# A change to a kernel

A Trainium2 kernel in raw Bass. Each change is traced through the code before it is run; then its result is given, and at the end why.

## The inputs

From the reference program:

~~~python
D_MODEL = 1024
BATCH = 1
SEQ = 256
DEPTH = 1
N_Q_HEADS = 8
N_KV_HEADS = 2
HEAD_DIM = 64
WINDOW = 128
ATTN_BLOCK = WINDOW
ROPE_THETA = 10000.0
MLSTM_HEADS = 4
MLSTM_HEAD_DIM = 128
MLSTM_CHUNK = 64
CONV_WIDTH = 4
D_FF = -(-8 * D_MODEL // (3 * 256)) * 256
NORM_EPS = 1e-6
ATTN_Q_WIDTH = N_Q_HEADS * HEAD_DIM
ATTN_KV_WIDTH = N_KV_HEADS * HEAD_DIM
MLSTM_WIDTH = MLSTM_HEADS * MLSTM_HEAD_DIM
IN_SPLIT_SIZES = (ATTN_Q_WIDTH, ATTN_KV_WIDTH, ATTN_KV_WIDTH,
                  MLSTM_WIDTH, MLSTM_WIDTH, MLSTM_WIDTH, MLSTM_WIDTH,
                  MLSTM_HEADS, MLSTM_HEADS, D_MODEL, D_MODEL)
IN_WIDTH = sum(IN_SPLIT_SIZES)
MIX_A = D_MODEL // 2
MIX_B = D_MODEL - MIX_A
CHUNK = 128
A_GROUPS = 4
A_GROUP_DIM = MIX_A // A_GROUPS
B_HEAD_DIM = 64
B_HEADS = MIX_B // B_HEAD_DIM
LORA_W = 64
LORA_A = 64
LORA_G = 160
RWKV_COLS = 3 * MIX_B + LORA_W + LORA_A + LORA_G
IN_COLS = 2 * MIX_A + RWKV_COLS
ALPHA = (2 * DEPTH) ** 0.25
BETA = (8 * DEPTH) ** -0.25
def setup_inputs(seed=0):
    out = dict(first_inputs(seed))
    for name, value in second_inputs(seed + 1).items():
        if name != "x":
            out[name + "_2"] = value
    return out
def setup_inputs(seed=0):
    import zlib
    import numpy as np
    out = dict(_drawn_inputs(seed))
    spreads = {}
    factors = {'conv_b': 8.0,
     'attn_sinks': 8.0,
     'mlstm_norm_w': 3.187,
     'g_post_ffn': 2.826,
     'emb_ln_b_2': 2.793,
     'b_ada_2': 4.908,
     'sg_ln_g_2': 29.749,
     'sg_ln_b_2': 64.0,
     'b_s_2': 6.971,
     'w_up_2': 8.0,
     'a0_2': 8.0,
     'a_up_2': 2.899,
     'k_k_2': 23.105,
     'k_a_2': 7.474,
     'r_k_2': 2.978,
     'lnx_g_2': 27.967,
     'lnx_b_2': 64.0,
     'ln1_b_2': 2.819,
     'ln2_b_2': 2.906}
    for name, (base, spread) in spreads.items():
        noise = np.random.default_rng([zlib.crc32(name.encode()), seed]).standard_normal(out[name].shape)
        drawn = base * np.exp(spread * noise) if base else spread * noise
        out[name] = __import__('jax').numpy.asarray(drawn.astype(out[name].dtype))
    for name, factor in factors.items():
        out[name] = (out[name] * factor).astype(out[name].dtype)
    return out
~~~

## The kernel

This version passes the check below. Parts that the changes do not touch are left out, as marked.

~~~python
import math
import numpy as np
import concourse.bass as bass
from concourse import mybir
from contextlib import ExitStack
S = 256
D = 1024
P = 128
MT = S // P
KT = D // P
FF = 2816
FT = FF // P
HQ, HG, DH = 8, 2, 64
# ... lines 14 to 22 stand in the diff
GN_EPS = 64e-5
ALPHA = 2 ** 0.25
TWO_PI_1 = 6.28125
# ... lines 26 to 32 left out
for _name, _n in (("ident", 128), ("attn", 256), ("chunk_t", 128), ("ws", 128), ("ar", 128), ("low", 64),
                  ("b8", 64), ("o8", 64), ("o16", 64), ("o32", 64), ("eye2", 64), ("pairs", 128),
# ... lines 35 to 38 left out
def constants():
# ... lines 40 to 62 left out
    put("pairs", p // L == f // L)
# ... lines 64 to 71 left out
ROWS1 = (("g_pre_mix", 8), ("g_pre_ffn", 8), ("conv_w", 32), ("conv_b", 8))
ROWS2 = (("mu_shift_2", 15), ("w0_2", 4), ("a0_2", 4), ("k_k_2", 4), ("k_a_2", 4),
         ("r_k_2", 4), ("lnx_g_2", 4), ("lnx_b_2", 4), ("b_s_2", 4))
def first_rows(rows):
    at, out = 0, {}
    for name, n in rows:
        out[name] = (at, at + n)
        at += n
    return out, at
def stream():
    head = ["c0", "c1", "c2", "c3", "o_if", "qm", "km", "c4", "vm", "c5", "qa", "c6", "kva", "c7", "g0", "c8", "g1",
            "c9", "g2", "g3", "ba0", "ba1", "bm0", "bm1", "wo0", "wo1"]
    first = [x for j in range(FT // 2) for x in ([f"ff{j}"] + ([f"c{10 + j // 2}"] if j % 2 else []))]
    first += [x for i in range(FT // 2) for x in ([f"dA{i}"] + ([f"c{15 + i // 3}"] if i in (1, 4, 7) else []))]
# ... lines 86 to 92 stand in the diff
ITEMS = stream()
def build(nc, A, out):
    fp = mybir.dt.float32
# ... lines 96 to 99 left out
    with ctx:
        sems = {}
        def sem(name):
            if name not in sems:
                sems[name] = ctx.enter_context(nc.semaphore(name))
            return sems[name]
# ... lines 106 to 112 left out
        def rounded(name, at, shape):
            return nc.alloc_sbuf_tensor_at(name, [P] + shape, fr, offset=arena_at + 4 * at)
        hh = rounded("hh", ARENA, [KT, S])
        hl = rounded("hl", ARENA + 2048, [KT, S])
        raw = sb("raw", [P, RAW, SLOT])
        whi = ctx.enter_context(nc.sbuf_tensor("whi", [P, HL, SLOT], fr))
        wlo = ctx.enter_context(nc.sbuf_tensor("wlo", [P, HL, SLOT], fr))
        acc = sb("acc", [P, 2, 512])
        xt = sb("xt", [P, MT, D])
        xn = sb("xn", [P, MT * D])
        bc = sb("bc", [P, 4, D])
        bcs = sb("bcs", [P, 3, 512])
        bsm = sb("bsm", [P, 16])
        gg = sb("gg", [P, D])
        cst = sb("cst", [P, CONST_N])
        vraw = hreg[:, 0:256].rearrange("p (i n) -> p i n", i=2)
        v1, n1 = first_rows(ROWS1)
        v2, n2 = first_rows(ROWS2)
# ... lines 131 to 134 left out
        cc = sb("cc", [P, 2, 8])
# ... lines 136 to 141 left out
        def region(at, n):
            assert at + n <= ARENA, (at, n)
            return arena[:, at:at + n]
# ... lines 145 to 168 left out
        wT = bc[:, 2, :].rearrange("p (h m n) -> p h m n", h=HM, m=MT)
        sw = bc[:, 3, :].rearrange("p (h m n) -> p h m n", h=HM, m=MT)
# ... lines 171 to 177 left out
        ffh, ffl = rounded("ffh", 0, [FT, S]), rounded("ffl", FT * S, [FT, S])
        sil = region(2 * FT * S, 2 * 512).rearrange("p (b n) -> p b n", b=2)
        ffp = region(2 * FT * S + 1024, 2 * 512).rearrange("p (b n) -> p b n", b=2)
# ... lines 181 to 187 left out
        tmp = [take(1024).rearrange("p (j n) -> p j n", j=4) for _ in range(7)]
# ... lines 189 to 194 left out
        xs = bc[:, 2, 512:768].rearrange("p (j n) -> p j n", j=4)
        us = bc[:, 2, 768:1024].rearrange("p (j n) -> p j n", j=4)
# ... lines 197 to 204 left out
        lup = bc[:, 0, 0:512]
        gu0 = bc[:, 0, 512:1024]
        gu1 = bc[:, 1, 0:512]
        wsr = bc[:, 1, 512:1024].rearrange("p (g n) -> p g n", g=4)
        wsT = bc[:, 2, 0:512].rearrange("p (g n) -> p g n", g=4)
        gmT = bc[:, 3, :].rearrange("p (j n) -> p j n", j=4)
# ... lines 211 to 213 left out
        def wsrc(w, r0, nk, c0, n):
            return w[0, r0:r0 + nk * P, c0:c0 + n].rearrange("(k p) n -> p k n", p=P)
        def cut(buf, i, nk, n):
            return buf[:, i, 0:nk * n].rearrange("p (k n) -> p k n", k=nk)
        IN1 = {"o_if": (2304, 520), "qm": (768, 512), "km": (1280, 512), "vm": (1792, 512), "qa": (0, 512),
               "kva": (512, 256), "g0": (2824, 512), "g1": (3336, 512), "g2": (3848, 512), "g3": (4360, 512)}
        IN2 = {"pu": (0, 512), "pv": (512, 512), "r": (1024, 512), "k": (1536, 512), "v": (2048, 512),
               "lora": (2560, 288)}
# ... lines 222 to 269 stand in the diff
        POOL_ITEMS = ["pu", "ff0", "gf0"]
        counts = {"dve": 0, "pool": 0}
        ready = []
        for name, *_ in order:
            who = "pool" if name in POOL_ITEMS else "dve"
            counts[who] += 1
            ready.append((who, counts[who]))
        of_split = {o[6]: b for b, o in enumerate(order) if o[6] is not None}
        def piece_place(a):
# ... lines 279 to 285 left out
                return bank[2 * (a % 2)], a - 1 if a == 17 else 0
            if a in (18, 19):
                return bank[a - 12], 0
# ... lines 289 to 318 stand in the diff
        @block.sync
        def _(sp):
            sp.dma_start(xt[:, :, :], A["x"][0].rearrange("(m p) n -> p m n", p=P)).then_inc(sem("x_in"), 16)
            for b, (_, _, nk, width, parts, _, _) in enumerate(order):
                if b >= RAW:
                    who, count = ready[b - RAW]
                    sp.wait_ge(sem(f"{who}_blocks"), count)
                for src, a, z in parts:
                    sp.dma_start(cut(raw, b % RAW, nk, width)[:, :, a:z], src).then_inc(sem(f"raw{b % RAW}_in"), 16)
# ... lines 328 to 332 left out
        def _(pool):
# ... lines 334 to 341 left out
            def start_piece(a):
                i, c0 = PIECES[a]
                if a >= 2:
                    pool.wait_ge(sem("piece_done"), a - 1)
                pool.memset(acc[:, a % 2, :], 0.0).then_inc(sem("acc_zero"), 1)
                pool.wait_ge(sem("acc_zero"), a + 1)
                pool.dma_start(acc[0:1, a % 2, :], (A["b_ada"], A["b_ada_2"])[i][0:1, c0:c0 + 512])\
                    .then_inc(sem(f"acc{a % 2}_started"), 16)
            def spread(dst, src, s):
                pool.dma_start(dst, src.partition_broadcast(P)).then_inc(s, 16)
            def prepare(name):
                if name[0] == "c" and int(name[1:]) >= 1:
                    a = int(name[1:])
                    for x in ([] if a == 21 else [22, 23] if a == 22 else [a + 1] if a < 23 else []):
                        start_piece(x)
                if name in POOL_ITEMS:
# ... lines 358 to 376 stand in the diff
            pool.dma_start(lup[0:64, :], A["w_up_2"][0]).then_inc(sem("lora_in"), 16)
            pool.dma_start(lup[64:128, :], A["a_up_2"][0]).then_inc(sem("lora_in"), 16)
            pool.dma_start(gu0, A["g_up_2"][0, 0:128, :]).then_inc(sem("lora_in"), 16)
            pool.dma_start(gu1[96:128, :], A["g_up_2"][0, 128:160, :]).then_inc(sem("lora_in"), 16)
            pool.dma_start(wsr, A["w_s_2"][0].rearrange("g t s -> t g s")).then_inc(sem("ws_in"), 16)
            pool.memset(praw[:, :, 0:1], 0.0).then_inc(sem("pads2"), 1)
            pool.wait_ge(sem("h_ready"), 6)
            pool.memset(ms, 0.0).then_inc(sem("pads2"), 1)
            pool.memset(reset, 1.0).then_inc(sem("pads2"), 1)
            pool.wait_ge(sem("pads2"), 3)
            pool.memset(reset.rearrange("p (q n) -> p q n", q=16)[:, :, 0:1], 0.0).then_inc(sem("pads2"), 1)
# ... lines 388 to 397 stand in the diff
            a = A[name]
            if name == "conv_w":
                return a[0].rearrange("j (t p) -> (j t) p", p=P)
            if name == "b_s_2":
                return a[0]
            if name == "r_k_2":
                return a[0].rearrange("(t h) n -> t (h n)", h=2)
            return a[0].rearrange("(t p) -> t p", p=P)
        @block.scalar
        def _(act):
# ... lines 408 to 412 left out
            def item(name):
                pair, _, z = place[name]
                act.wait_ge(sem("blocks_done"), z)
                return bank[2 * (pair % 2)], bank[2 * (pair % 2) + 1]
# ... lines 417 to 435 stand in the diff
                    act.wait_ge(sem(f"raw{b % RAW}_in"), count)
                    if g >= HL:
                        act.wait_ge(sem("blocks_done"), g - HL + 1)
                    act.activation(whi[:, g % HL, 0:nk * width], raw[:, b % RAW, 0:nk * width], ACT.Copy)\
# ... lines 440 to 452 left out
            def branch_gates(n):
                for h, b in enumerate(item(f"g{n}")):
# ... lines 455 to 458 left out
            for m in range(MT):
                act.activation(xn[:, m * D:(m + 1) * D], xt[:, m, :], ACT.Square,
# ... lines 461 to 467 stand in the diff
            split("qm")
            b0, b1 = item("o_if")
            act.activation(osig[:, 0, :], b0[:, :], ACT.Sigmoid).then_inc(sem("osig_ready"), 1)
            freed("o_if", act.activation(osig[:, 1, :], b1[:, :], ACT.Sigmoid))
            split("km")
            act.wait_ge(sem("angles"), 1)
            act.activation(cossin, rsc[:, 1], ACT.Sin).then_inc(sem("cossin_ready"), 1)
            for t0, name, nxt in ((0, "qm", "vm"), (4, "km", None)):
                for h, b in enumerate(item(name)):
# ... lines 477 to 483 left out
                if nxt:
                    split(nxt)
# ... lines 486 to 493 left out
            for m, b in enumerate(item("vm")):
                ins = act.activation(vaug[:, m, :, 0:128], b[:, :].rearrange("p (h n) -> p h n", h=HM), ACT.Copy)
                ins.then_inc(sem("v_ready"), 1) if m == 0 else freed("vm", ins)
            split("qa")
            split("kva")
# ... lines 499 to 507 left out
            split("g0")
# ... lines 509 to 513 left out
            split("g1")
            branch_gates(0)
            split("g2")
            branch_gates(1)
            split("g3")
# ... lines 519 to 533 left out
            split("ba0")
            split("ba1")
# ... lines 536 to 555 left out
            split("bm0")
            split("bm1")
# ... lines 558 to 561 left out
            split("wo0")
            split("wo1")
# ... lines 564 to 574 left out
            split("ff0")
# ... lines 576 to 582 left out
            def feed_forward(letter, down, n):
                for j in range(FT // 2):
                    if j + 1 < FT // 2:
                        split(f"{letter}{j + 1}")
                    g, _ = item(f"{letter}{j}")
                    q = n * (FT // 2) + j
# ... lines 589 to 594 left out
                for i in range(FT // 2):
                    split(f"{down}{i}")
            feed_forward("ff", "dA", 0)
            act.wait_ge(sem("blocks_done"), place["dA10"][2])
# ... lines 599 to 604 left out
            split("pu")
            std(5, 126, 128)
            scale_h(2)
            for name, dst, nxt in (("pu", gu, "pv"), ("pv", gv, "r")):
                split(nxt)
                act.wait_ge(sem("h_ready"), 6)
                for m, b in enumerate(item(name)):
# ... lines 612 to 616 left out
            for t0, name, nxt in ((0, "r", "k"), (4, "k", "v"), (8, "v", "lora")):
                split(nxt)
                for h, b in enumerate(item(name)):
# ... lines 620 to 622 left out
            b0, b1 = item("lora")
            act.activation(praw[:, 12:14, 1:257], b0[:, :].rearrange("p (t n) -> p t n", t=2), ACT.Copy)\
               .then_inc(sem("praw_ready"), 1)
            freed("lora", act.activation(praw[:, 14, 1:257], b1[:, 0:256], ACT.Copy))
# ... lines 627 to 634 left out
            for n, (dst, off) in enumerate(((lw, "w0_2"), (av, "a0_2"))):
# ... lines 636 to 652 left out
            for n, dst in enumerate((btok, ktok, vtok)):
# ... lines 654 to 668 left out
            split("wo2")
# ... lines 670 to 673 left out
            split("wo3")
            split("gf0")
# ... lines 676 to 680 left out
        def _(dve):
# ... lines 682 to 686 left out
            def item(name):
                pair, _, z = place[name]
                dve.wait_ge(sem("blocks_done"), z)
                return bank[2 * (pair % 2)], bank[2 * (pair % 2) + 1]
            def freed(name, ins):
                ins.then_inc(sem(f"pair{place[name][0] % 2}_free"), 1)
# ... lines 693 to 700 stand in the diff
            def rms_rows(n):
                dve.wait_ge(sem("squares"), 2 * n + 2)
# ... lines 703 to 705 left out
            def pair_wait(name):
                dve.wait_ge(sem(f"pair{place[name][0] % 2}_free"), place[name][0] // 2 + 1)
            def collect_piece(a, gpost=None):
                i, c0 = PIECES[a]
                dve.wait_ge(sem("piece_done"), a + 1)
                b0, _ = piece_place(a)
                if a in GATES:
                    dst = gg[:, c0 % 1024:c0 % 1024 + 512]
                    ins = dve.tensor_copy(dst, b0[:, :]) if gpost is None else \
                        TT(dst, b0[:, :], gpost[:, c0 % 1024:c0 % 1024 + 512], ALU.mult)
                else:
                    ins = dve.tensor_copy(modT[:, i, c0 // P:c0 // P + 4], b0[:, 0:4])
                ins.then_inc(sem("piece_used"), 1)
                dve.wait_ge(sem("piece_used"), a + 1)
            def gains(u, g):
                i, c0 = u // 2, (32 if u % 2 else 8)
                sc = modT[:, i, c0:c0 + 8]
# ... lines 723 to 726 left out
            def scale_h(u):
# ... lines 728 to 733 left out
                for n in range(2):
                    t = slice(4 * n, 4 * n + 4)
                    dve.wait_ge(sem("hh_ready"), 2 * u + n + 1)
                    TT(hl[:, t, :], hx[:, t, :], hh[:, t, :].bitcast(fp), ALU.subtract).then_inc(sem("h_ready"), 1)
            prepare("c0")
            for i, (dst, n) in enumerate(((v1T, n1), (v2T, n2))):
# ... lines 740 to 749 left out
            collect_piece(3)
            gains(0, v1T[:, v1["g_pre_mix"][0]:v1["g_pre_mix"][1]])
# ... lines 752 to 758 stand in the diff
            for m in range(MT):
                for f in range(2):
# ... lines 761 to 767 left out
            for piece in (TWO_PI_1, TWO_PI_2, TWO_PI_3):
                a2, r2 = (v.rearrange("p m f c -> p (m f c)") for v in (ang, red))
                step(STT(a2, r2, -piece, a2, ALU.mult, ALU.add))
# ... lines 771 to 777 stand in the diff
            dve.wait_ge(sem("osig_ready"), 1)
            dve.wait_ge(sem(f"pair{place['o_if'][0] % 2}_free"), place["o_if"][0] // 2 + 1)
# ... lines 780 to 791 stand in the diff
                else:
                    dve.wait_ge(sem(f"pair{place[name][0] % 2}_free"), place[name][0] // 2 + 1)
# ... lines 794 to 796 left out
                for j in range(1, 4):
                    step(STT(qk[:, t, :], conv_in[:, t, j:j + 256], w(j), qk[:, t, :], ALU.mult, ALU.add))
# ... lines 799 to 805 stand in the diff
                return rows[0:4, i, :].rearrange("p (c n) -> p c n", c=NCH)
            dve.wait_ge(sem("log_ready"), 1)
# ... lines 808 to 829 left out
            prepare("kva")
# ... lines 831 to 843 left out
            for m, b in enumerate(item("qa")):
# ... lines 845 to 857 left out
                    step(TT(q4[:, g, :, 0, :], fa[:, g, :, 0, :], fb[:, g, :, 1, :], ALU.subtract))
                    step(TT(q4[:, g, :, 1, :], fa[:, g, :, 1, :], fb[:, g, :, 0, :], ALU.add))
# ... lines 860 to 866 stand in the diff
                dve.nop().then_inc(sem("qr_ready"), 1)
                step(dve.tensor_copy(va[:, m, :], b[:, 128:256]))
                dve.nop().then_inc(sem("va_ready"), 1)
            dve.nop().then_inc(sem(f"pair{place['kva'][0] % 2}_free"), 1)
# ... lines 871 to 877 stand in the diff
            step(dve.tensor_copy(st[:, 64:96], bank[7][:, 0:32]))
            step(dve.tensor_copy(st[:, 96:112], bank[7][:, 32:48]))
# ... lines 880 to 884 left out
                            C("chunk_t").unsqueeze(1).to_broadcast([P, MT, P]), ALU.add))
            dve.nop().then_inc(sem("arg_ready"), 1)
# ... lines 887 to 893 stand in the diff
                TT(kw[:, m, :, :], bank[4 + m][:, :].rearrange("p (h n) -> p h n", h=HM), bcast(wk, 128), ALU.mult)\
                    .then_inc(sem("kw_ready"), 1)
# ... lines 896 to 902 left out
            collect_piece(9, bc[:, 0, :])
# ... lines 904 to 916 left out
            sink = bsm[:, 8:16]
# ... lines 918 to 989 left out
            for n in range(4):
                dve.wait_ge(sem(f"pair{place[f'g{n}'][0] % 2}_free"), place[f"g{n}"][0] // 2 + 1)
            prepare("bm0")
            for n in range(2):
                if n:
                    prepare("bm1")
                for h, b in enumerate(item(f"ba{n}")):
# ... lines 997 to 999 left out
                dve.nop().then_inc(sem(f"pair{place[f'ba{n}'][0] % 2}_free"), 1)
            for n in range(2):
                for h, b in enumerate(item(f"bm{n}")):
# ... lines 1003 to 1005 left out
                dve.nop().then_inc(sem(f"pair{place[f'bm{n}'][0] % 2}_free"), 1)
# ... lines 1007 to 1012 left out
            def post_rms(n, banks, free, squares):
# ... lines 1014 to 1026 left out
                for name in free:
                    dve.nop().then_inc(sem(f"pair{place[name][0] % 2}_free"), 1)
# ... lines 1029 to 1034 left out
            dve.wait_ge(sem("std_ready"), 3)
            for m in range(MT):
                TS(xn[:, m * D:(m + 1) * D], xt[:, m, :], st[:, 4 + m:5 + m], None, ALU.mult)\
# ... lines 1038 to 1049 stand in the diff
                    _, up = item(name)
                    dve.wait_ge(sem("sil_ready"), q + 1)
                    if j >= 2:
# ... lines 1053 to 1055 left out
                    dve.nop().then_inc(sem(f"pair{place[name][0] % 2}_free"), 1)
# ... lines 1057 to 1060 left out
                    at = names.index(name) + 1
                    while names[at][0] == "c":
                        a = int(names[at][1:])
                        collect_piece(a, gpost if a in GATES else None)
                        at += 1
                for i in range(FT // 2):
# ... lines 1067 to 1073 stand in the diff
            feed_forward("ff", "dA", 0, 10, bc[:, 1, :])
            dve.wait_ge(sem("blocks_done"), place["dA10"][2])
            post_rms(1, [(bank[4], bank[5]), (bank[6], bank[7])], (), 4)
            def layer_norm(n, g, b):
# ... lines 1078 to 1085 left out
                dve.wait_ge(sem("std_ready"), n)
                for m in range(MT):
                    step(TS(xt[:, m, :], xt[:, m, :], mv[:, m, 0:1], st[:, 126 + m:127 + m], ALU.subtract, ALU.mult))
# ... lines 1089 to 1095 stand in the diff
            scale_h(2)
            prepare("pv")
            dve.wait_ge(sem("ws_turned"), 1)
# ... lines 1099 to 1112 left out
            dve.wait_ge(sem("gstd_ready"), 1)
            for m in range(MT):
                step(TS(gv[:, m, :], gv[:, m, :], mv[:, m, 0:1], st[:, 132 + m:133 + m], ALU.subtract, ALU.mult))
# ... lines 1116 to 1125 stand in the diff
            pair_wait("pu")
            prepare("lora")
            for m in range(MT):
                dve.wait_ge(sem("sg_done"), m + 1)
                for g in range(4):
                    c0 = v2["b_s_2"][0] + g
                    step(STT(gu[:, m, 128 * g:128 * g + 128], bank[4 + m][:, 128 * g:128 * g + 128],
                             v2T[:, c0:c0 + 1], gu[:, m, 128 * g:128 * g + 128], ALU.add, ALU.mult))
# ... lines 1134 to 1150 left out
            for name in ("r", "k", "v", "lora"):
# ... lines 1152 to 1156 left out
            def col(name, j):
                c0 = v2[name][0] + j
                return v2T[:, c0:c0 + 1]
# ... lines 1160 to 1207 left out
            for n, dst in enumerate((gB, gK)):
# ... lines 1209 to 1242 left out
            for lvl, name in enumerate(("o16", "o32", None)):
# ... lines 1244 to 1293 left out
            prepare("wo3")
            w0, w1 = item("wo2"), item("wo3")
            post_ln([(w0[0], w1[0]), (w0[1], w1[1])])
# ... lines 1297 to 1303 stand in the diff
            feed_forward("gf", "dB", 1, 22, None)
            dve.wait_ge(sem("blocks_done"), place["dB10"][2])
            post_ln([(bank[4], bank[5]), (bank[6], bank[7])])
            for m in layer_norm(7, bc[:, 2, :], bc[:, 3, :]):
                dve.nop().then_inc(sem("y_out"), 1)
        @block.tensor
        def _(pe):
            mm = nc.tensor.matmul
            tr = nc.tensor.transpose
            def start_item(name):
                pair, _, _ = place[name]
                if pair >= 2:
                    pe.wait_ge(sem(f"pair{pair % 2}_free"), pair // 2)
                return bank[2 * (pair % 2)], bank[2 * (pair % 2) + 1]
            def weights(g):
                b = of_split[g]
                _, i, nk, width, _, _, _ = order[b]
                who, count = ready[b]
                pe.wait_ge(sem(f"{who}_blocks"), count)
                return i, nk, cut(whi, g % HL, nk, width), cut(wlo, g % HL, nk, width)
            def piece(a):
# ... lines 1325 to 1331 stand in the diff
                else:
                    for t in range(4):
                        last = mm(b0[:, t:t + 1], acc[:, a % 2, t * P:(t + 1) * P], C("ones")[:, 0:1],
                                  start=True, stop=True)
                last.then_inc(sem("piece_done"), 1)
            def tokens_out(name, n, src, extra=None, half_ready=None):
                banks = start_item(name)
                xh, xl = src
                _, g0, g1 = place[name]
# ... lines 1341 to 1347 stand in the diff
                            t = slice(m * P, (m + 1) * P)
                            for k in range(nk):
                                kk_ = nk * i + k
                                first, end = g == g0 and k == 0, g == g1 - 1 and k == nk - 1
                                c = slice(c0, c0 + cn)
                                mm(dsts[m], xh[:, kk_, t], wh[:, k, c], start=first, stop=False)
                                mm(dsts[m], xh[:, kk_, t], wl[:, k, c], start=False, stop=False)
                                last = mm(dsts[m], xl[:, kk_, t], wh[:, k, c], start=False, stop=end)
                    last.then_inc(sem("blocks_done"), 1)
            def features_out(name, cols, src, half_ready=None):
                banks = start_item(name)
                xh, xl = src
                _, g0, g1 = place[name]
# ... lines 1361 to 1367 stand in the diff
                        for k in range(nk):
                            kk_ = nk * i + k
                            first = g == g0 and k == 0 and t == in_bank[0]
                            end = g == g1 - 1 and k == nk - 1 and t == in_bank[-1]
                            c = slice(c0, c0 + P)
                            mm(o, wh[:, k, c], xh[:, kk_, :], start=first, stop=False)
                            mm(o, wh[:, k, c], xl[:, kk_, :], start=False, stop=False)
                            last = mm(o, wl[:, k, c], xh[:, kk_, :], start=False, stop=end)
# ... lines 1376 to 1381 left out
                                  src(m)[:, k * P:(k + 1) * P], ident)
                        if k % 2 and m == MT - 1:
                            last.then_inc(sem("hx_turned"), 1)
# ... lines 1385 to 1393 stand in the diff
                piece(a)
            tokens_out("o_if", 512, modulated, extra=512, half_ready=0)
            features_out("qm", four, modulated)
# ... lines 1397 to 1403 left out
            piece(4)
            tokens_out("vm", 512, modulated)
            piece(5)
            tokens_out("qa", 512, modulated)
            piece(6)
            tokens_out("kva", 256, modulated)
            piece(7)
            pe.wait_ge(sem("rows_exp"), 4)
            for m in range(MT):
                for q, r in enumerate((0, 4, 5, 6)):
# ... lines 1414 to 1424 left out
            piece(8)
# ... lines 1426 to 1441 left out
            pe.wait_ge(sem(f"pair{place['vm'][0] % 2}_free"), place["vm"][0] // 2 + 1)
# ... lines 1443 to 1445 left out
            piece(9)
# ... lines 1447 to 1469 left out
            def scores(m, h, b, at, n):
                g, i = h // 4, h % 4
                half = slice(64 * g, 64 * g + 64)
                return mm(b[:, at:at + n], qT[half, i, m * P:(m + 1) * P], kT[half, S - n if m else 0:S if m else n],
# ... lines 1474 to 1548 left out
            pe.wait_ge(sem("merged_ready"), 2)
            tokens_out("wo0", 512, merged)
# ... lines 1551 to 1568 stand in the diff
                            for c in range(2):
                                o, cs = bank[4 + 2 * m + c][:, :], slice(512 * c, 512 * c + 512)
                                mm(o, ffh[:, t, x], wh[:, k, cs], start=(t == 0), stop=False)
# ... lines 1572 to 1579 stand in the diff
            tokens_out("pv", 512, modulated)
            pe.wait_ge(sem("ws_in"), 16)
# ... lines 1582 to 1585 left out
            piece(18)
            features_out("k", four, modulated)
            piece(19)
            features_out("v", four, modulated)
            features_out("lora", [0, P, 288 - P], modulated)
# ... lines 1591 to 1605 left out
            for n, half in enumerate((slice(0, 64), slice(64, 128))):
# ... lines 1607 to 1639 left out
            for j in range(4):
                last = mm(bank[6 + j // 2][:, 256 * (j % 2):256 * (j % 2) + 256], C("pairs"), dtmp[:, j, :],
# ... lines 1642 to 1651 left out
            for n, src in enumerate((bT, kTt, pm[:, 8:12, :])):
# ... lines 1653 to 1661 left out
            for n, src in enumerate((bT, kTt)):
# ... lines 1663 to 1677 left out
            def product(n, lhsT, rhs, ready):
                for h in range(2):
                    pe.wait_ge(sem("inv_ready"), ready + h)
# ... lines 1681 to 1707 left out
            for c in range(NCH):
                if c:
                    pe.wait_ge(sem("m_ready"), c)
                for q, _, j, r in each(4 * c, 4 * c + 4):
# ... lines 1712 to 1715 left out
                for q, _, j, r in each(4 * c, 4 * c + 4):
# ... lines 1717 to 1719 left out
                if c < NCH - 1:
                    for q, _, j, r in each(4 * c, 4 * c + 4):
# ... lines 1722 to 1726 left out
                for q, _, j, r in each(4 * c, 4 * c + 4):
# ... lines 1728 to 1733 left out
            for j in range(4):
                last = mm(bank[4 + j // 2][:, 256 * (j % 2):256 * (j % 2) + 256], C("pairs"), yT[:, j, :],
# ... lines 1736 to 1742 left out
            piece(20)
            piece(21)
# ... lines 1745 to 1749 left out
_INS = ["x", "c", "positions", "w_ada", "b_ada", "g_pre_mix", "g_post_mix", "w_in", "b_if", "conv_w", "conv_b",
        "attn_sinks", "mlstm_norm_w", "w_branch_attn", "w_branch_mlstm", "w_out", "g_pre_ffn", "g_post_ffn",
        "w_ffn_gate", "w_ffn_up", "w_ffn_down", "c_2", "emb_ln_g_2", "emb_ln_b_2", "w_ada_2", "b_ada_2", "w_in_2",
        "mu_shift_2", "sg_ln_g_2", "sg_ln_b_2", "w_s_2", "b_s_2", "w0_2", "w_up_2", "a0_2", "a_up_2", "g_up_2",
        "k_k_2", "k_a_2", "r_k_2", "lnx_g_2", "lnx_b_2", "w_out_2", "ln1_g_2", "ln1_b_2", "w_ffn_in_2",
        "w_ffn_out_2", "ln2_g_2", "ln2_b_2"]
# ... lines 1756 to 1771 left out
~~~

## The check

Each version is built for the chip and then run in the instruction-level simulator with its race detector on. The run must end, and the outputs must be finite and agree with the reference within bounds. A version can fail by a data race, a semaphore race, a deadlock, NaN or inf, wrong values, a read of memory that it has not written, or a refusal by the build. The simulator fills memory that was never written with NaN and refuses most reads of bytes that still belong to an earlier tile. The race detector takes semaphore waits and drains, with what follows from them, as order. Queue order serves between TensorE's matmuls and transposes, except in the row-tile case below; on another engine it does not order a compute instruction's write after an earlier compute instruction's read, whatever the distance. It also counts as data races, when nothing orders them, two engines on one PSUM bank and 32-partition quadrant, reads included; two matmuls from different row tiles of one tiling mode into one bank and quadrant; and two Pool instructions in which different Q7 cores both read or both write the same 16 partitions, the cores being counted from each operand's start partition. A wait on an engine's compute instruction covers its earlier compute instructions. Most reads of SBUF or PSUM bytes last written under another tensor's name are refused, padding included.

## Change 1, to the kernel above

~~~diff
--- before.py
+++ after.py
@@ -14,9 +14,9 @@
 HM, DM = 4, 128
 L = 64
 NCH = S // L
-SLOT = 4 * 520
-RAW = 3
-HL = 2
+SLOT = 2 * 520
+RAW = 6
+HL = 4
 NEG = -1e30
 EPS = 1e-6
 LN_EPS = 1e-5
@@ -86,7 +86,7 @@
     middle = ["pu", "pv", "r", "c18", "k", "c19", "v", "lora", "c20", "c21", "wo2", "wo3"]
     second = [x for j in range(FT // 2) for x in ([f"gf{j}"] + ([f"c{18 + j}"] if j in (4, 5) else []))]
     second += [f"dB{i}" for i in range(FT // 2)]
-    return [(n, 1 if n[0] in "bd" or n == "kva" else 2) for n in head + first + middle + second]
+    return head + first + middle + second
 PIECES = [(0, 512 * i) for i in (0, 1, 2, 3, 6, 7, 8, 9, 4, 5, 10, 11)] + \
          [(1, 512 * i) for i in (0, 1, 2, 3, 6, 7, 8, 9, 4, 5, 10, 11)]
 GATES = (8, 9, 10, 11, 20, 21, 22, 23)
@@ -222,48 +222,58 @@
         def sources(name):
             if name in IN1 or name in IN2:
                 w, (c0, n) = (A["w_in"], IN1[name]) if name in IN1 else (A["w_in_2"], IN2[name])
-                nk = 8 if name == "kva" else 4
+                nk = 4 if name == "kva" else 2
                 return [(nk, n, [(wsrc(w, P * k, nk, c0, n), 0, n)]) for k in range(0, 8, nk)]
             if name[0] == "c":
                 i, c0 = PIECES[int(name[1:])]
                 w = (A["w_ada"], A["w_ada_2"])[i][0, :, c0:c0 + 512].rearrange("(p k) n -> p k n", k=8)
-                return [(4, 512, [(w[:, k:k + 4, :], 0, 512)]) for k in (0, 4)]
+                return [(2, 512, [(w[:, k:k + 2, :], 0, 512)]) for k in range(0, 8, 2)]
             if name[0] == "b":
                 w = A["w_branch_attn"] if name[1] == "a" else A["w_branch_mlstm"]
-                return [(4, 512, [(wsrc(w, 0, 4, 512 * int(name[2]), 512), 0, 512)])]
+                return [(2, 512, [(wsrc(w, P * k, 2, 512 * int(name[2]), 512), 0, 512)]) for k in (0, 2)]
             if name[:2] == "wo":
                 n = int(name[2])
                 w = (A["w_out"], A["w_out_2"])[n // 2]
-                return [(4, 512, [(wsrc(w, P * k, 4, 512 * (n % 2), 512), 0, 512)]) for k in (0, 4)]
+                return [(2, 512, [(wsrc(w, P * k, 2, 512 * (n % 2), 512), 0, 512)]) for k in range(0, 8, 2)]
             if name[:2] == "ff":
                 c0 = 256 * int(name[2:])
-                return [(4, 512, [(wsrc(A["w_ffn_gate"], P * k, 4, c0, 256), 0, 256),
-                                  (wsrc(A["w_ffn_up"], P * k, 4, c0, 256), 256, 512)]) for k in (0, 4)]
+                return [(2, 512, [(wsrc(A["w_ffn_gate"], P * k, 2, c0, 256), 0, 256),
+                                  (wsrc(A["w_ffn_up"], P * k, 2, c0, 256), 256, 512)]) for k in range(0, 8, 2)]
             if name[:2] == "gf":
                 c0 = 256 * int(name[2:])
-                return [(4, 512, [(wsrc(A["w_ffn_in_2"], P * k, 4, c0, 256), 0, 256),
-                                  (wsrc(A["w_ffn_in_2"], P * k, 4, FF + c0, 256), 256, 512)]) for k in (0, 4)]
+                return [(2, 512, [(wsrc(A["w_ffn_in_2"], P * k, 2, c0, 256), 0, 256),
+                                  (wsrc(A["w_ffn_in_2"], P * k, 2, FF + c0, 256), 256, 512)]) for k in range(0, 8, 2)]
             w = A["w_ffn_down"] if name[1] == "A" else A["w_ffn_out_2"]
-            return [(2, 1024, [(wsrc(w, 2 * P * int(name[2:]), 2, 0, 1024), 0, 1024)])]
+            return [(1, 1024, [(wsrc(w, P * (2 * int(name[2:]) + k), 1, 0, 1024), 0, 1024)]) for k in (0, 1)]
         place, order, split_n, pairs = {}, [], 0, 0
         total = [0] * RAW
-        for name, n in ITEMS:
-            pair = None
+        def with_piece(name):
+            at = ITEMS.index(name) + 1
+            alone = name[0] == "c" or name == "lora" or at == len(ITEMS)
+            return None if alone or ITEMS[at][0] != "c" else ITEMS[at]
+        mixed = [with_piece(name) for name in ITEMS]
+        for name in ITEMS:
+            if name in mixed:
+                continue
+            own = [(name, i, x) for i, x in enumerate(sources(name))]
             if name[0] not in "cd":
-                pair = pairs
+                place[name] = (pairs, split_n, split_n + len(own))
                 pairs += 1
-            blocks = sources(name)
-            assert len(blocks) == n, name
-            first = split_n
-            for i, (nk, width, parts) in enumerate(blocks):
+            elif name[0] == "d":
+                place[name] = (None, split_n, split_n + len(own))
+            blocks = own
+            if with_piece(name):
+                other = [(with_piece(name), i, x) for i, x in enumerate(sources(with_piece(name)))]
+                n = min(len(own), len(other))
+                blocks = [b for two in zip(own, other) for b in two] + own[n:] + other[n:]
+            for what, i, (nk, width, parts) in blocks:
                 b = len(order)
                 total[b % RAW] += 16 * len(parts)
                 split = None
-                if name[0] != "c":
+                if what[0] != "c":
                     split = split_n
                     split_n += 1
-                order.append((name, i, nk, width, parts, total[b % RAW], split))
-            place[name] = (pair, first, split_n)
+                order.append((what, i, nk, width, parts, total[b % RAW], split))
         at_block = {}
         for b, o in enumerate(order):
             at_block.setdefault(o[0], []).append(b)
@@ -289,30 +299,31 @@
             return bank[4 + a % 2], a - 1 if 12 <= a < 15 else 0
         block = ctx.enter_context(nc.Block())
         def prepare_on(eng, me, name):
-            for b in at_block[name]:
-                _, i, nk, width, _, landed, g = order[b]
+            for b in sorted(at_block[name] + at_block.get(with_piece(name), [])):
+                what, i, nk, width, _, landed, g = order[b]
                 who, count = ready[b]
-                assert who == me, (who, me, name)
+                if who != me:
+                    continue
                 if g is not None:
                     eng.wait_ge(sem("hi_ready"), g + 1)
                     eng.tensor_tensor(wlo[:, g % HL, 0:nk * width], raw[:, b % RAW, 0:nk * width],
                                       whi[:, g % HL, 0:nk * width].bitcast(fp), ALU.subtract)\
                        .then_inc(sem(f"{me}_blocks"), 1)
                     continue
-                a = int(name[1:])
+                a = int(what[1:])
                 which = PIECES[a][0]
                 eng.wait_ge(sem(f"raw{b % RAW}_in"), landed)
                 if i == 0:
                     eng.wait_ge(sem(f"acc{a % 2}_started"), 16 * (a // 2 + 1))
-                    eng.wait_ge(sem("c_in"), 32)
+                    eng.wait_ge(sem("small_in"), 48)
                     if a >= 12:
                         eng.wait_ge(sem("cs_ready"), 1)
                 w = cut(raw, b % RAW, nk, width)
-                for k in range(4):
-                    n = 8 * a + 4 * i + k
+                for k in range(nk):
+                    n = 8 * a + nk * i + k
                     if n:
                         eng.wait_ge(sem("sums"), n)
-                    eng.scalar_tensor_tensor(acc[:, a % 2, :], w[:, k, :], cc[:, which, 4 * i + k:4 * i + k + 1],
+                    eng.scalar_tensor_tensor(acc[:, a % 2, :], w[:, k, :], cc[:, which, n % 8:n % 8 + 1],
                                              acc[:, a % 2, :], ALU.mult, ALU.add).then_inc(sem("sums"), 1)
                 eng.wait_ge(sem("sums"), n + 1)
                 eng.nop().then_inc(sem(f"{me}_blocks"), 1)
@@ -358,19 +369,19 @@
                     prepare_on(pool, "pool", name)
             for a in range(2):
                 start_piece(a)
-            spread(bsm[:, 0:8], A["b_if"][0], sem("spread1"))
-            spread(bsm[:, 8:16], A["attn_sinks"][0], sem("spread1"))
-            spread(bcs[:, 0, :], A["mlstm_norm_w"][0], sem("spread1"))
-            spread(bcs[:, 1, :], A["sg_ln_g_2"][0], sem("spread1"))
-            spread(bcs[:, 2, :], A["sg_ln_b_2"][0], sem("spread1"))
-            spread(bc[:, 0, :], A["g_post_mix"][0], sem("spread1"))
-            spread(bc[:, 1, :], A["g_post_ffn"][0], sem("spread1"))
-            names = [x for x, _ in ITEMS]
+            spread(bsm[:, 0:8], A["b_if"][0], sem("spreads"))
+            spread(bsm[:, 8:16], A["attn_sinks"][0], sem("spreads"))
+            spread(bcs[:, 0, :], A["mlstm_norm_w"][0], sem("spreads"))
+            spread(bcs[:, 1, :], A["sg_ln_g_2"][0], sem("spreads"))
+            spread(bcs[:, 2, :], A["sg_ln_b_2"][0], sem("spreads"))
+            spread(bc[:, 0, :], A["g_post_mix"][0], sem("spreads"))
+            spread(bc[:, 1, :], A["g_post_ffn"][0], sem("spreads"))
+            names = ITEMS
             for name in names[:names.index("ff1")]:
                 prepare(name)
             pool.wait_ge(sem("h_ready"), 4)
-            spread(bc[:, 2, :], A["emb_ln_g_2"], sem("spread2"))
-            spread(bc[:, 3, :], A["emb_ln_b_2"], sem("spread2"))
+            spread(bc[:, 2, :], A["emb_ln_g_2"], sem("spreads"))
+            spread(bc[:, 3, :], A["emb_ln_b_2"], sem("spreads"))
             for name in names[names.index("ff1"):names.index("pv")]:
                 prepare(name)
             pool.wait_ge(sem("emb_done"), 2)
@@ -388,10 +399,10 @@
             for name in names[names.index("pv"):names.index("wo2")]:
                 prepare(name)
             pool.wait_ge(sem("yb_ready"), 1)
-            spread(bc[:, 0, :], A["ln1_g_2"][0], sem("spread3"))
-            spread(bc[:, 1, :], A["ln1_b_2"][0], sem("spread3"))
-            spread(bc[:, 2, :], A["ln2_g_2"][0], sem("spread3"))
-            spread(bc[:, 3, :], A["ln2_b_2"][0], sem("spread3"))
+            spread(bc[:, 0, :], A["ln1_g_2"][0], sem("spreads"))
+            spread(bc[:, 1, :], A["ln1_b_2"][0], sem("spreads"))
+            spread(bc[:, 2, :], A["ln2_g_2"][0], sem("spreads"))
+            spread(bc[:, 3, :], A["ln2_b_2"][0], sem("spreads"))
             for name in names[names.index("wo2"):]:
                 prepare(name)
         def flat(name):
@@ -417,19 +428,19 @@
             def freed(name, ins):
                 ins.then_inc(sem(f"pair{place[name][0] % 2}_free"), 1)
             act.dma_start(cst[:, :], A["const"]).then_inc(sem("const_in"), 16)
-            act.dma_start(cc[:, 0, :], A["c"][0].rearrange("(p k) -> p k", k=8)).then_inc(sem("c_in"), 16)
-            act.dma_start(cc[:, 1, :], A["c_2"][0].rearrange("(p k) -> p k", k=8)).then_inc(sem("c_in"), 16)
+            act.dma_start(cc[:, 0, :], A["c"][0].rearrange("(p k) -> p k", k=8)).then_inc(sem("small_in"), 16)
+            act.dma_start(cc[:, 1, :], A["c_2"][0].rearrange("(p k) -> p k", k=8)).then_inc(sem("small_in"), 16)
             act.dma_start(posi[:, :], A["positions"][0].rearrange("(m p) -> p m", p=P),
-                          allow_slow_non_contiguous=True).then_inc(sem("pos_in"), 16)
+                          allow_slow_non_contiguous=True).then_inc(sem("small_in"), 48)
             for i, (tab, where) in enumerate(((ROWS1, v1), (ROWS2, v2))):
                 for name, n in tab:
                     a, b = where[name]
                     if name == "mu_shift_2":
                         act.dma_start(vraw[a:b - 1, i, :], A[name][0, 0:14 * P].rearrange("(t p) -> t p", p=P))\
-                           .then_inc(sem(f"vec{i}_in"), 16)
-                        act.dma_start(vraw[b - 1:b, i, :], A[name][:, 1824 - P:1824]).then_inc(sem(f"vec{i}_in"), 16)
+                           .then_inc(sem("vectors_in"), 16)
+                        act.dma_start(vraw[b - 1:b, i, :], A[name][:, 1824 - P:1824]).then_inc(sem("vectors_in"), 16)
                     else:
-                        act.dma_start(vraw[a:b, i, :], flat(name)).then_inc(sem(f"vec{i}_in"), 16)
+                        act.dma_start(vraw[a:b, i, :], flat(name)).then_inc(sem("vectors_in"), 16)
             def split(name):
                 for b in at_block[name]:
                     _, _, nk, width, _, count, g = order[b]
@@ -461,7 +472,7 @@
                                accum_out=st[:, m:m + 1]).then_inc(sem("squares"), 1)
             act.wait_ge(sem("var_ready"), 1)
             act.activation(st[:, 4:6], st[:, 2:4], ACT.Sqrt).then_inc(sem("std_ready"), 1)
-            act.wait_ge(sem("c_in"), 32)
+            act.wait_ge(sem("small_in"), 48)
             act.activation(cc[:, 1, :], cc[:, 1, :], ACT.Silu).then_inc(sem("cs_ready"), 1)
             scale_h(0)
             split("o_if")
@@ -693,8 +704,7 @@
             def bcast(ap, n):
                 return ap.unsqueeze(len(ap.shape)).to_broadcast(list(ap.shape) + [n])
             def prepare(name):
-                if name not in POOL_ITEMS:
-                    prepare_on(dve, "dve", name)
+                prepare_on(dve, "dve", name)
             TT = dve.tensor_tensor
             TS = dve.tensor_scalar
             STT = dve.scalar_tensor_tensor
@@ -752,7 +762,7 @@
             scale_h(0)
             prepare("o_if")
             prepare("qm")
-            dve.wait_ge(sem("pos_in"), 16)
+            dve.wait_ge(sem("small_in"), 48)
             dve.wait_ge(sem("const_in"), 16)
             step(dve.tensor_copy(st[:, 10:12], posi[:, :]))
             ang, red = rsc[:, 0], rsc[:, 1]
@@ -771,7 +781,7 @@
             step(TS(ang[:, :, 1, :], ang[:, :, 1, :], math.pi / 2, None, ALU.add))
             TS(red, ang, SIN_MAX, -SIN_MAX, ALU.min, ALU.max).then_inc(sem("angles"), 1)
             item("o_if")
-            dve.wait_ge(sem("spread1"), 7 * 16)
+            dve.wait_ge(sem("spreads"), 7 * 16)
             for m in range(MT):
                 TT(st[:, 240 + 8 * m:248 + 8 * m], bank[4 + m][:, 0:8], bsm[:, 0:8], ALU.add)\
                     .then_inc(sem("if_ready"), 1)
@@ -780,12 +790,10 @@
             for m in range(MT):
                 step(TT(osig[:, m, :], osig[:, m, :], bcs[:, 0, :], ALU.mult))
             prepare("km")
-            prepare("c4")
             for t in range(8):
                 if t == 4:
                     prepare("vm")
                     collect_piece(4)
-                    prepare("c5")
                 name = "qm" if t < 4 else "km"
                 if t % 4 < 2:
                     dve.wait_ge(sem("conv_raw"), t // 4 + 1)
@@ -799,7 +807,6 @@
             dve.nop().then_inc(sem("conv_done"), 1)
             prepare("qa")
             collect_piece(5)
-            prepare("c6")
             def row(i):
                 return rows[0:4, i, :]
             def chunked(i):
@@ -860,7 +867,6 @@
                 dve.nop().then_inc(sem("qr_ready"), 1)
             dve.nop().then_inc(sem(f"pair{place['qa'][0] % 2}_free"), 1)
             collect_piece(6)
-            prepare("c7")
             for m, b in enumerate(item("kva")):
                 k4 = kr[:, m, :].rearrange("p (g f c) -> p g f c", g=HG, f=2)
                 step(rotate(b[:, 0:128], HG, m, lambda f: k4[:, :, f, :]))
@@ -871,7 +877,6 @@
             prepare("g0")
             collect_piece(7)
             gains(1, v1T[:, v1["g_pre_ffn"][0]:v1["g_pre_ffn"][1]])
-            prepare("c8")
             dve.wait_ge(sem("silu_done"), 2)
             TS(qk[:, 4:8, :], qk[:, 4:8, :], DM ** -0.5, None, ALU.mult).then_inc(sem("k_scaled"), 1)
             dve.wait_ge(sem("cols_turned"), 1)
@@ -887,7 +892,6 @@
             prepare("g1")
             dve.wait_ge(sem("if_ready"), 2)
             collect_piece(8, bc[:, 0, :])
-            prepare("c9")
             for m in range(MT):
                 dve.wait_ge(sem("kc_turned"), m + 1)
                 wk = st[:, 64 + 16 * m + 4:64 + 16 * m + 8]
@@ -1038,12 +1042,11 @@
                     .then_inc(sem("xn_ready"), 1)
             scale_h(1)
             def feed_forward(letter, down, n, pieces, gpost):
-                names = [x for x, _ in ITEMS]
+                names = ITEMS
                 for j in range(FT // 2):
                     name = f"{letter}{j}"
                     at = names.index(name) + 1
                     while names[at][0] == "c":
-                        prepare(names[at])
                         at += 1
                     prepare(names[at]) if names[at][0] != "d" else None
                     q = n * (FT // 2) + j
@@ -1067,7 +1070,6 @@
                     prepare(f"{down}{i}")
                     if n == 0 and i in (1, 4, 7):
                         a = 15 + i // 3
-                        prepare(f"c{a}")
                         collect_piece(a)
                         if a == 15:
                             gains(2, None)
@@ -1089,7 +1091,7 @@
                     step(TT(xt[:, m, :], xt[:, m, :], g, ALU.mult))
                     step(TT(xt[:, m, :], xt[:, m, :], b, ALU.add))
                     yield m
-            dve.wait_ge(sem("spread2"), 32)
+            dve.wait_ge(sem("spreads"), 9 * 16)
             for m in layer_norm(5, bc[:, 2, :], bc[:, 3, :]):
                 dve.nop().then_inc(sem("emb_done"), 1)
             prepare("pu")
@@ -1116,10 +1118,8 @@
                 step(TT(gv[:, m, :], gv[:, m, :], bcs[:, 1, :], ALU.mult))
                 step(TT(gv[:, m, :], gv[:, m, :], bcs[:, 2, :], ALU.add))
                 dve.nop().then_inc(sem("gv_ready"), 1)
-            prepare("c18")
             prepare("k")
             collect_piece(18)
-            prepare("c19")
             prepare("v")
             collect_piece(19)
             gains(3, None)
@@ -1297,7 +1297,7 @@
             for name in ("wo2", "wo3"):
                 dve.nop().then_inc(sem(f"pair{place[name][0] % 2}_free"), 1)
             prepare("gf0")
-            dve.wait_ge(sem("spread3"), 64)
+            dve.wait_ge(sem("spreads"), 13 * 16)
             for m in layer_norm(6, bc[:, 0, :], bc[:, 1, :]):
                 dve.nop().then_inc(sem("ln1_done"), 1)
             scale_h(3)
@@ -1325,7 +1325,7 @@
                 b0, used = piece_place(a)
                 if used:
                     pe.wait_ge(sem("piece_used"), used)
-                who, count = ready[at_block[f"c{a}"][1]]
+                who, count = ready[at_block[f"c{a}"][-1]]
                 pe.wait_ge(sem(f"{who}_blocks"), count)
                 if a in GATES:
                     last = mm(b0[:, :], C("ones"), acc[:, a % 2, :], start=True, stop=True)
@@ -1341,7 +1341,7 @@
                 for g in range(g0, g1):
                     i, nk, wh, wl = weights(g)
                     if half_ready is not None:
-                        pe.wait_ge(sem("h_ready"), half_ready + i + 1)
+                        pe.wait_ge(sem("h_ready"), half_ready + nk * i // 4 + 1)
                     for dsts, c0, cn in ([([bank[4][:, 0:8], bank[5][:, 0:8]], extra, 8)] if extra else []) + \
                             [([banks[0][:, 0:n], banks[1][:, 0:n]], 0, n)]:
                         for m in range(MT):
@@ -1361,7 +1361,7 @@
                 for g in range(g0, g1):
                     i, nk, wh, wl = weights(g)
                     if half_ready is not None:
-                        pe.wait_ge(sem("h_ready"), half_ready + i + 1)
+                        pe.wait_ge(sem("h_ready"), half_ready + nk * i // 4 + 1)
                     for t, c0 in enumerate(cols):
                         o = banks[t // 2][:, 256 * (t % 2):256 * (t % 2) + 256]
                         in_bank = [x for x in range(len(cols)) if x // 2 == t // 2]
@@ -1385,9 +1385,8 @@
             four = [0, P, 2 * P, 3 * P]
             modulated = (hh, hl)
             pe.wait_ge(sem("const_in"), 16)
-            pe.wait_ge(sem("vec0_in"), 16 * len(ROWS1))
+            pe.wait_ge(sem("vectors_in"), 16 * (len(ROWS1) + len(ROWS2) + 1))
             tr(bank[4][:, 0:n1], vraw[0:n1, 0, :], ident[0:n1, 0:n1]).then_inc(sem("vec_turned"), 1)
-            pe.wait_ge(sem("vec1_in"), 16 * (len(ROWS2) + 1))
             tr(bank[5][:, 0:n2], vraw[0:n2, 1, :], ident[0:n2, 0:n2]).then_inc(sem("vec_turned"), 1)
             turn_h(lambda m: xn[:, m * D:(m + 1) * D], "xn_ready", 0)
             for a in range(4):
@@ -1551,18 +1550,16 @@
             tokens_out("wo1", 512, merged)
             turn_h(lambda m: xn[:, m * D:(m + 1) * D], "xn_ready", 2)
             def feed_forward(letter, down, n):
-                names = [x for x, _ in ITEMS]
+                names = ITEMS
                 for j in range(FT // 2):
                     name = f"{letter}{j}"
                     features_out(name, four, modulated, half_ready=2 + 4 * n if j == 0 else None)
                     if names[names.index(name) + 1][0] == "c":
                         piece(int(names[names.index(name) + 1][1:]))
                 pe.wait_ge(sem("piece_used"), 24 if n else 15)
-                for i in range(FT // 2):
-                    g = place[f"{down}{i}"][1]
-                    _, nk, wh, wl = weights(g)
+                for t in range(FT):
+                    _, nk, wh, wl = weights(place[f"{down}0"][1] + t)
                     for k in range(nk):
-                        t = nk * i + k
                         pe.wait_ge(sem("ff_ready"), n * (FT // 2) + t // 2 + 1)
                         for m in range(MT):
                             x = slice(m * P, (m + 1) * P)
@@ -1572,8 +1569,8 @@
                                 mm(o, ffh[:, t, x], wl[:, k, cs], start=False, stop=False)
                                 last = mm(o, ffl[:, t, x], wh[:, k, cs], start=False, stop=(t == FT - 1))
                     last.then_inc(sem("blocks_done"), 1)
-                    if n == 0 and i in (1, 4, 7):
-                        piece(15 + i // 3)
+                    if n == 0 and t in (3, 9, 15):
+                        piece(15 + t // 6)
             feed_forward("ff", "dA", 0)
             turn_h(lambda m: xt[:, m, :], "emb_done", 0)
             tokens_out("pu", 512, modulated, half_ready=4)
~~~

### Trace

1. The hunks, in diff order.
 - Constants: SLOT goes 2080 to 1040 words, RAW 3 to 6, HL 2 to 4 (`raw`, `whi`, `wlo`).
 - `stream` returns plain names.
 - `sources`: half-size blocks. `with_piece`/`mixed`: an item's blocks interleave with the following c item. `place`, `order` and `total` are rebuilt.
 - `prepare_on`: sorted merged blocks, skip instead of assert, wait on `small_in` 48, new `n % 8` index into `cc`.
 - Pool: `spread1/2/3` become `spreads`. `names = ITEMS`.
 - Scalar: `c_in` and `pos_in` become `small_in`, with increments 16, 16, 48. `vec0_in`/`vec1_in` become `vectors_in`.
 - Vector: separate `prepare("cN")` calls removed. Waits on `small_in` 48 and `spreads` 7, 9, 13 times 16.
 - Tensor: last block of a piece, `half_ready + nk * i // 4 + 1`, one `vectors_in` wait, down loop over 22 blocks with pieces at t = 3, 9, 15.

2. Space and shapes. 3·2080 = 6·1040 and 2·2080 = 4·1040, so no growth. The largest block is `o_if`, 2·520 = 1040, which fits exactly. `kva` is 4·256 = 1024 and a down block is 1·1024. `cut` takes 0:nk*n, inside the slot.

3. Block coverage. `qm`: k in 0, 2, 4, 6, so i = 0..3 and `kk_ = 2*i + k` covers 0..7. `kva`: k in 0, 4 gives 0..7. `ba0`: k in 0, 2 gives 0..3. `dA3`: rows P*6 and P*7, matching t = 6, 7 through `place["dA0"][1] + t`. Splits of the d items are consecutive because c blocks do not advance `split_n`, so that sum holds. `place["dA10"][2]` is the count after 22 down blocks, and `blocks_done` rises once per block.

4. Pieces. For c0, n = 8a + 2i + k: i = 0 gives 0, 1; i = 1 gives 2, 3; i = 3 gives 6, 7. `n % 8` equals 2i + k, the k row of `w_ada` in that block. For a middle case, a = 10, i = 2, k = 1: n = 85, index 5, correct. `at_block[...][-1]` is the fourth block, which carries the final count. Closed.

5. Does the interleaving misplace a ready count? `order` for km begins km0, c4_0, km1, c4_1, and `prepare_on` walks `sorted(at_block["km"] + at_block["c4"])`, the same sequence. `ready` counts in `order`. `pu`, `ff0` and `gf0` are followed by `pv`, `ff1` and `gf1`, so no pool item carries a piece. DVE calling `prepare` on a pool item now skips it through `if who != me: continue`. `lora` is excluded from mixing, so c20 stays separate; the calls for c20 and c21 lie in omitted lines.

6. Can earlier accumulation deadlock? c5 now runs inside `prepare("vm")`, before `collect_piece(4)`. It needs `start_piece(5)`, which waits `piece_done` 4, i.e. pieces 0..3, done before `o_if`. c6 inside `qa` needs `piece_done` 5, i.e. piece 4, whose c4 work finished in `prepare("km")`. c7 inside `kva` needs piece 5, after `vm`, and c5 is done by then. c8 in `g0` needs piece 6, and c9 in `g1` needs piece 7, collected just before. c10 in `ff1` needs piece 8; its `start_piece(10)` is issued at c9, before the pool's `h_ready` 4 wait. c15 in dA1 needs `piece_done` 14. c22 and c23 need pieces 20 and 21. No cycle appears in the printed lines.

7. Split side. For `km`, g = 8..11 and Scalar waits `blocks_done` g − 3 = 5..8, which are the `qm` blocks (4..7), already supplied. The item-to-slot ratio is as before: four blocks over four slots against two over two. The sync queue waits for block b − 6. The down loop issues pieces at t = 3, 9, 15, the second blocks of dA1, dA4, dA7; 15 + t // 6 gives 15, 16, 17.

8. `half_ready`: nk = 2, i = 0, 1 wait +1 (features 0..3); i = 2, 3 wait +2. This matches the two four-tile halves `scale_h` signals.

9. `vectors_in`: ROWS1 issues 4 DMAs. ROWS2 issues 9 plus one extra for `mu_shift_2`, 10 in all. The wait is 16·(4 + 9 + 1) = 224, the exact total. Nothing else increments it, so every DMA must have landed.

10. `spreads`: does a later spread supply an earlier wait? The first seven total 112 and DVE waits 112. Spreads 8 and 9 come after the pool's `h_ready` 4 wait, which needs DVE's `scale_h(1)`, issued after that wait. The last four follow `yb_ready`, which comes after the second-layer work past DVE's 144 wait; its increment is in omitted lines. 13·16 = 208 is the full total. Closed as far as printed.

11. `small_in`. The increments are `cc[:, 0, :]` with 16, `cc[:, 1, :]` with 16, and `posi` with `.then_inc(sem("small_in"), 48)`. The total is 80. Every wait is `wait_ge(sem("small_in"), 48)`: before each first piece block on DVE, before Silu on Scalar, before the `posi` copy. Is 48 reachable without all three? The `posi` DMA alone supplies 48, with neither `c` nor `c_2` landed. The three share one issuing engine, but the Trainium skill's page on DMA says completion is not FIFO per issuing engine and only the completion semaphore orders landing. It also says that for an increment above 16 that is a multiple of 16 the sequencer adds the excess, so 48 is a legal increment, and the excess 32 carries no proof that data landed. Different sets of increments therefore meet the wait at 48.

12. Consequence. DVE in `prepare("c0")` reads `cc[:, which, n % 8:n % 8 + 1]` right after this wait, and Scalar applies Silu to `cc[:, 1, :]` in place after it. The reads of `cc` are not covered by a threshold that needs both `cc` DMAs. Even the `posi` copy is unsafe: 16 + 16 plus an early 16 of the excess would reach 48. Earlier text used `c_in` at 32 with total 32, and `pos_in` at 16 with total 16, both exact.

13. Weighing. The block reshaping, interleaving, piece order, `vectors_in` and `spreads` hold in the printed lines. The one fault is `small_in`: total 80 against waits of 48, met on the very first piece. It is a wait that different increments can satisfy, present in every schedule. The unordered `cc` read is the same fault seen as a data race, but the ambiguous wait comes first. The forecast is a semaphore race at the first `small_in` wait.

Verdict before the run: it fails with a semaphore race (chance of passing: 8 in 100).

### Result

The version failed with a semaphore race.

~~~text
SemaphoreRace: DVE (I-2025) waits for semaphore $125 small_in >= 48, which can be met by Activation (I-936) (incremented it to 16), Activation (I-937) (incremented it to 32), Activation (I-938) (incremented it to 80) and also by Activation (I-938) (incremented it to 80): on hardware the wait may pass after either.
~~~

## Trying a fix

Step 11 of the trace found this fault. In the message, I-936 and I-937 are the two `cc` loads, reaching 16 and 32; I-938 is the `posi` load, whose 48 lifts `small_in` to 80. With 16 there instead, the total equals every printed wait of 48.

~~~diff
--- before.py
+++ after.py
@@ -432,5 +432,5 @@
             act.dma_start(cc[:, 1, :], A["c_2"][0].rearrange("(p k) -> p k", k=8)).then_inc(sem("small_in"), 16)
             act.dma_start(posi[:, :], A["positions"][0].rearrange("(m p) -> p m", p=P),
-                          allow_slow_non_contiguous=True).then_inc(sem("small_in"), 48)
+                          allow_slow_non_contiguous=True).then_inc(sem("small_in"), 16)
             for i, (tab, where) in enumerate(((ROWS1, v1), (ROWS2, v2))):
                 for name, n in tab:
~~~

Three loads now give 16 + 16 + 16 = 48, so no wait on `small_in` can pass before both halves of `cc` and `posi` have landed. The printed waits stay reachable, and nothing later increments the semaphore. The patch adds no space. What remains is a second fault hidden by the early stop: the interleaved pieces, or the shared `spreads`, whose last four increments rest on the left-out `yb_ready`. The printed order of both looks sound. Chance of passing: 88 in 100.

The patched version passed the check.

The run confirms that with three increments of 16 the build, the simulator and the race detector accept the whole version; it was not run on a chip. The patch cures the fault, since 48 now needs all three loads. It gives up no part of the change: the loads still share `small_in`. DVE and Scalar waits meant for `cc` now also wait for `posi`, but the merge and its threshold of 48 had asked for that.

## Why change 1 failed

The deciding rule, from the message, is that a wait must not be satisfiable by different sets of increments. Before the change exact totals protected these lines: `c_in` was awaited at 32 of 32, and `pos_in` at 16 of 16.

A chip could be harmed (not run). The Trainium skill's page on DMA says that completion is not FIFO per issuing engine, and that two DMAs in flight on one semaphore can fill each other's count. The multiply-adds and the in-place Silu could then use stale `cc` values.

The trace in hindsight. The forecast was right, and step 11 decided it.

Steps 5 and 10 leaned on left-out lines, for the c20 and c21 calls and for the increment of `yb_ready`.

The patched version's pass settles, under this check, the doubts on block interleaving, on `vectors_in` at 224 and on `spreads` at 112, 144 and 208, since its only difference from the failing version is the one increment.

To carry over. When several DMA loads that may be in flight together are merged onto one semaphore, add up their increments and compare the sum with each wait. A wait meant to cover all of them must equal that sum, because a smaller threshold can be met while one load is still in flight. An increment ordered after the wait, or after the increments that the wait counts, stays out of the sum, which is why `spreads` may be awaited at 112 and at 144 although its total is 208.
